# A change to a kernel

A Trainium2 kernel in raw Bass. Each change is traced through the code before it is run; then its result is given, and at the end why.

## The inputs

From the reference program:

~~~python
D_MODEL = 1024
BATCH = 1
SEQ = 1024
DEPTH = 1
ATT_HEADS = 8
ATT_HEAD_DIM = 64
ATT_WIDTH = ATT_HEADS * ATT_HEAD_DIM
Q_BLOCK = 128
CONV_WIDTH = 512
CONV_TAPS = 31
SC_WIDTH = 512
SC_TAPS = 3
N_BRANCH = 3
_IN_SIZES = (ATT_WIDTH, ATT_WIDTH, ATT_WIDTH, ATT_HEADS,
             CONV_WIDTH, CONV_WIDTH, SC_WIDTH, SC_WIDTH, SC_WIDTH)
IN_COLS = sum(_IN_SIZES)
IN_SPLITS = [sum(_IN_SIZES[:i + 1]) for i in range(len(_IN_SIZES) - 1)]
N_EXPERTS = 32
N_GROUPS = 8
EXPERTS_PER_GROUP = N_EXPERTS // N_GROUPS
TOP_K = 2
EXPERT_FF = 512
DISPATCH_BLOCK = 256
DEEPNORM_ALPHA = (2 * DEPTH) ** 0.25
DEEPNORM_BETA = (8 * DEPTH) ** -0.25
LN_EPS = 1e-5
kernel_name = "fox_conformer_shortconv_grouped_moe_deepnorm"
_drawn_inputs = setup_inputs
def setup_inputs(seed: int = 0) -> dict:
    key = jax.random.key(seed)
    ks = jax.random.split(key, 24)
    f32 = jnp.float32
    L, D = DEPTH, D_MODEL
    nrm = lambda k, shape: jax.random.normal(k, shape, f32)
    x = nrm(ks[0], (BATCH, SEQ, D))
    w_in = nrm(ks[1], (L, D, IN_COLS)) * D ** -0.5
    b_forget = 3.0 + 0.1 * nrm(ks[2], (L, ATT_HEADS))
    conv_w = nrm(ks[3], (L, CONV_TAPS, CONV_WIDTH)) * CONV_TAPS ** -0.5
    conv_b = 0.02 * nrm(ks[4], (L, CONV_WIDTH))
    conv_ln_g = 1.0 + 0.02 * nrm(ks[5], (L, CONV_WIDTH))
    conv_ln_b = 0.02 * nrm(ks[6], (L, CONV_WIDTH))
    sc_w = nrm(ks[7], (L, SC_TAPS, SC_WIDTH)) * SC_TAPS ** -0.5
    w_branch = nrm(ks[8], (L, N_BRANCH, ATT_WIDTH, D)) * (ATT_WIDTH ** -0.5 * DEEPNORM_BETA)
    w_gate = nrm(ks[9], (L, N_BRANCH, D, D)) * D ** -0.5
    b_gate = 0.02 * nrm(ks[10], (L, N_BRANCH, D))
    w_out = nrm(ks[11], (L, D, D)) * (D ** -0.5 * DEEPNORM_BETA)
    ln1_g = 1.0 + 0.02 * nrm(ks[12], (L, D))
    ln1_b = 0.02 * nrm(ks[13], (L, D))
    w_up = nrm(ks[14], (L, N_EXPERTS, D, 2 * EXPERT_FF)) * D ** -0.5
    w_down = nrm(ks[15], (L, N_EXPERTS, EXPERT_FF, D)) * (EXPERT_FF ** -0.5 * DEEPNORM_BETA)
    ln2_g = 1.0 + 0.02 * nrm(ks[16], (L, D))
    ln2_b = 0.02 * nrm(ks[17], (L, D))
    w_router = nrm(ks[18], (D, N_EXPERTS)) * D ** -0.5
    b_router = 0.01 * nrm(ks[19], (N_EXPERTS,))
    return {"x": x, "w_in": w_in, "b_forget": b_forget, "conv_w": conv_w,
            "conv_b": conv_b, "conv_ln_g": conv_ln_g, "conv_ln_b": conv_ln_b,
            "sc_w": sc_w, "w_branch": w_branch, "w_gate": w_gate, "b_gate": b_gate,
            "w_out": w_out, "ln1_g": ln1_g, "ln1_b": ln1_b, "w_up": w_up,
            "w_down": w_down, "ln2_g": ln2_g, "ln2_b": ln2_b,
            "w_router": w_router, "b_router": b_router}
def setup_inputs(seed=0):
    import zlib
    import numpy as np
    out = dict(_drawn_inputs(seed))
    spreads = {}
    factors = {'b_forget': 34.808,
     'conv_b': 3.859,
     'conv_ln_g': 4.329,
     'conv_ln_b': 7.729,
     'b_gate': 5.446,
     'ln2_g': 8.203,
     'ln2_b': 8.23}
    for name, (base, spread) in spreads.items():
        noise = np.random.default_rng([zlib.crc32(name.encode()), seed]).standard_normal(out[name].shape)
        drawn = base * np.exp(spread * noise) if base else spread * noise
        out[name] = __import__('jax').numpy.asarray(drawn.astype(out[name].dtype))
    for name, factor in factors.items():
        out[name] = (out[name] * factor).astype(out[name].dtype)
    return out
~~~

## The kernel

This version passes the check below. Parts that the changes do not touch are left out, as marked.

~~~python
import numpy as np
import concourse.bass as bass
from concourse import mybir
from contextlib import ExitStack
FP32 = mybir.dt.float32
FP32R = mybir.dt.float32r
BF16 = mybir.dt.bfloat16
I32 = mybir.dt.int32
ALU = mybir.AluOpType
ACT = mybir.ActivationFunctionType
AX = mybir.AxisListType
P = 128
SEQ = 1024
D = 1024
KT = D // P
TT = SEQ // P
HALF = 512
HEADS, DH = 8, 64
W = 512
CT = W // P
# ... lines 21 to 25 left out
KC = 4
# ... lines 27 to 33 left out
ROWS = ROW_BGATE + NBR * D // W
NE, NG, EPG, TOPK = 32, 8, 4, 2
FF = 512
NBLK = NE + (SEQ * TOPK) // P
NB1 = NBLK + 1
# ... lines 39 to 45 stand in the diff
KB = 1024
PASSES = 3
CONV_LINKS = CTAPS + STAPS
LN_D = 5
KINDS = ("g", "a", "c", "h", "b", "q", "k", "v")
COL = dict(g=G0, a=A0, c=C0, h=H0, b=B0, q=Q0, k=K0, v=V0)
# ... lines 52 to 56 left out
ORDER = (7, 0, 6, 1, 5, 2, 4, 3)
PAIRED = {2: 0, 3: 1, 6: 2, 7: 3}
# ... lines 59 to 65 left out
def program(nc, x, w_in, b_forget, conv_w, conv_b, conv_ln_g, conv_ln_b, sc_w,
# ... lines 67 to 70 left out
    def at(name, shape, dtype, kb):
        return nc.alloc_sbuf_tensor_at(name, shape, dtype, offset=base + int(kb * KB))
    def sem(name):
        return ctx.enter_context(nc.semaphore(name))
    with ctx:
# ... lines 76 to 78 left out
        x_raw = at("x_raw", [P, TT, D], FP32, 64)
# ... lines 80 to 109 left out
        pt_hi = [at("pt_hi0", [P, TT, 2 * P], FP32R, 112), at("pt_hi1", [P, KC, 2 * P], FP32R, 177)]
        pt_lo = [at("pt_lo0", [P, TT, 2 * P], FP32R, 120), at("pt_lo1", [P, KC, 2 * P], FP32R, 181)]
        prob = [at("prob0", [P, SEQ], FP32, 173), at("prob1", [P, HALF], FP32, 128)]
# ... lines 113 to 120 left out
        rmax = at("rmax", [P, 2], FP32, 206.25)
# ... lines 122 to 171 left out
        gates = at("gates", [P, TOPK, TT], FP32, 125.5)
        dest_i = at("dest_i", [P, TOPK, TT], I32, 125.75)
# ... lines 174 to 186 stand in the diff
        row_i = at("row_i", [P, 1], I32, 203.90625)
        e_hi = at("e_hi", [P, RSPL, D], FP32R, 0)
        e_lo = at("e_lo", [P, RSPL, D], FP32R, 24)
        xg = at("xg", [P, D], FP32, 48)
        xe_hi = at("xe_hi", [P, KT, P], FP32R, 52)
        xe_lo = at("xe_lo", [P, KT, P], FP32R, 56)
# ... lines 193 to 202 stand in the diff
        zsq = at("zsq", [P, D], FP32, 160)
        zst = at("zst", [P, TT, 16], FP32, 164)
        lng2 = at("lng2", [P, D], FP32, 124)
        lnb2 = at("lnb2", [P, D], FP32, 128)
# ... lines 207 to 213 left out
        z_d = nc.dram_tensor("z_d", [SEQ, D], FP32, kind="Internal").ap()
        rows_in, wf_in, forget_out = sem("rows_in"), sem("wf_in"), sem("forget_out")
        consts, pads, xt_t, xt_h, xt_l = sem("consts"), sem("pads"), sem("xt_t"), sem("xt_h"), sem("xt_l")
        cols_t, cols_ok, wf_h, wf_l, f_mm, f_act, f_dve = (sem(n) for n in (
            "cols_t", "cols_ok", "wf_h", "wf_l", "f_mm", "f_act", "f_dve"))
        raw_in = [sem(f"raw_in{i}") for i in range(RING)]
        hi_ok = sem("hi_ok")
        lo_ok = sem("lo_ok")
        w_used = sem("w_used")
        evac = [sem("evac0"), sem("evac1")]
        conv_chain = sem("conv_chain")
        sc_out, conv_out, conv_in, sc_in = sem("sc_out"), sem("conv_out"), sem("conv_in"), sem("sc_in")
        first_out, qkv_out = sem("first_out"), sem("qkv_out")
        qk_in, v_in, aug_in = sem("qk_in"), sem("v_in"), [sem("aug_in0"), sem("aug_in1")]
# ... lines 228 to 234 stand in the diff
        wo_in = [sem(f"wo_in{i}") for i in range(3)]
        wo_h, wo_l, par6_in, xres_in = sem("wo_h"), sem("wo_l"), sem("par6_in"), [sem("xres_in0"), sem("xres_in1")]
        ms_h, ms_l, y_mm, y1_ok, ln6, x1_ok, x1_out = (sem(n) for n in (
            "ms_h", "ms_l", "y_mm", "y1_ok", "ln6", "x1_ok", "x1_out"))
        rt_t1, rt_c, rt_mm, lg_ok = (sem(n) for n in ("rt_t1", "rt_c", "rt_mm", "lg_ok"))
        r_const, r_chain, r_exp, r_sel, r_cnt, r_vals, r_tab, r_done = (sem(n) for n in (
            "r_const", "r_chain", "r_exp", "r_sel", "r_cnt", "r_vals", "r_tab", "r_done"))
# ... lines 242 to 253 stand in the diff
        passed = sem("passed")
        block = ctx.enter_context(nc.Block())
        def flat(b, n=2):
# ... lines 257 to 262 stand in the diff
            return flat(0) if n % 2 == 0 else ps[:, 2, :]
        def o_bank(j):
# ... lines 265 to 271 left out
        def attended(n):
            return 4 * (n // TT) + PAIRED[n % TT]
        def nkeys(r):
            return 2 * (r // 2) + 2
# ... lines 276 to 282 stand in the diff
                    j = c // NCH
                    src = w_in[0, half * KC * P:(half + 1) * KC * P, j * P + COL[kind]:(j + 1) * P + COL[kind]]
                elif c < CC:
                    m, half = (c - CB) // 2, c % 2
                    src = w_gate[0, 1 + m // KT, half * KC * P:(half + 1) * KC * P, m % KT * P:(m % KT + 1) * P]
                else:
                    kind, j, half = STREAM[c - CC]
                    if kind == "g":
                        src = w_gate[0, 0, half * KC * P:(half + 1) * KC * P, j * P:(j + 1) * P]
                    else:
                        src = w_branch[0, j // KT, :, j % KT * P:(j % KT + 1) * P]
                sp.wait_ge(lo_ok, c + 1)
                sp.dma_start(w_raw[:, c % RING], src.rearrange("(k p) n -> p k n", p=P)).then_inc(raw_in[c % RING], 16)
            def load_qk(h):
                i, u = h // 2, h % 2
                if h >= 1:
                    sp.wait_ge(qk_l, 2 * h)
# ... lines 300 to 349 left out
            for c in range(CC + 4, CE + 6):
                if c < CE:
                    raw(c)
                if c == CC + 6:
                    sp.wait_ge(o_ok, 4 * HEADS)
                    sp.wait_ge(conv_out, 16 * CT)
# ... lines 356 to 368 left out
            sp.dma_start(w_rt[:], w_router.rearrange("(k p) n -> p k n", p=P)).then_inc(par6_in, 16)
            sp.dma_start(b_rt[:], b_router.partition_broadcast(P)).then_inc(par6_in, 16)
# ... lines 371 to 380 stand in the diff
            for t in range(TT):
                if t + 2 < TT:
                    sp.wait_ge(y1_ok, t + 1)
                    sp.dma_start(x_res[t % 2][:], x[0, (t + 2) * P:(t + 3) * P, :]).then_inc(xres_in[t % 2], 16)
# ... lines 385 to 418 stand in the diff
            for u in range(4):
                sp.wait_ge(out_dma[u], 16 * TT // 4)
        @block.gpsimd
        def _(pool):
# ... lines 423 to 435 left out
            def store_qkv(i):
                done = first_out if i == 0 else qkv_out
                for s, ok in ((0, evac[1]), (1, evac[0]), (2, evac[1])):
                    pool.wait_ge(ok, i * (len(KINDS) // 2) + (4 if s == 0 else 5))
                    pool.dma_start(qkv_d[s, i * P:(i + 1) * P, :], qkv[:, s * CT + i, :]).then_inc(done, 16)
            def split_qk(h):
                u = h % 2
                pool.wait_ge(qk_h, 3 * h + 2)
                nc.gpsimd.tensor_tensor(k_two[u][DH:P, :], k_raw[DH:P, :], k_two[u][DH:P, :], ALU.subtract).then_inc(qk_l, 1)
                nc.gpsimd.tensor_tensor(q_low[u][0:DH, :], q_raw[0:DH, :], q_dup[u][0:DH, :], ALU.subtract).then_inc(qk_l, 1)
# ... lines 446 to 453 left out
            for i in range(CT):
                if i == 3:
                    pool.wait_ge(f_dve, 6)
                    for side, row, src in ((0, 0, f_hi), (0, 1, f_lo), (0, 2, fc), (0, 3, fc),
                                           (1, 0, fe), (1, 1, fe), (1, 2, f_hi), (1, 3, f_lo)):
                        pool.dma_start(forget_d[:, side, row, :], src[:]).then_inc(forget_out, 16)
# ... lines 460 to 462 left out
                store_qkv(i)
                pool.wait_ge(conv_chain, (i + 1) * CONV_LINKS)
# ... lines 465 to 476 stand in the diff
            def steps(dst, pattern, base, channel_multiplier):
                nc.gpsimd.iota(dst, pattern, base=base, channel_multiplier=channel_multiplier,
# ... lines 479 to 490 left out
            with nc.gpsimd.Fori(0, TT) as t:
                pool.wait_ge(x1_ok, t + 1)
                pool.wait_ge(z_init, 16 * t)
                pool.sem_inc(passed, 1)
                nc.gpsimd.tensor_scalar(x1_scaled[:], x1[:], ALPHA, None, ALU.mult).then_inc(x1s_ok, 1)
                pool.wait_ge(x1s_ok, t + 1)
                pool.dma_start(z_d[bass.ds(t * P, P), :], x1_scaled[:]).then_inc(z_init, 16)
            def gather(b):
                if not isinstance(b, int) or b > 0:
                    pool.wait_ge(xg_in, 16 * b)
                    pool.sem_inc(passed, 1)
                nc.gpsimd.tensor_copy(tok_i[:], tok_tab[:, bass.ds(b, 1)]).then_inc(tok_ok, 1)
                pool.wait_ge(tok_ok, b + 1)
                pool.wait_ge(tx_ok, b + 1)
                pool.sem_inc(passed, 1)
# ... lines 506 to 508 left out
            def scatter(b1):
                if not isinstance(b1, int):
                    pool.wait_ge(ye_out, 16 * (b1 - 1))
# ... lines 512 to 520 left out
            pool.wait_ge(y_mm, TT)
            pool.wait_ge(r_tab, 1)
# ... lines 523 to 525 left out
            pool.wait_ge(r_done, 1)
            tail = nc.gpsimd.value_load(tail_i[0:1, 0:1], min_val=NE - 3, max_val=NBLK - 3)
            for b in range(3):
                gather(b)
            pool.wait_ge(z_init, 16 * TT)
# ... lines 531 to 539 left out
        def _(pe):
# ... lines 541 to 549 left out
            pe.sem_inc(w_used, RING)
            pe.sem_inc(e_used, RSPL)
            pe.sem_inc(tx_ok, 1)
            pe.wait_ge(consts, 6)
# ... lines 554 to 560 stand in the diff
            def in_mm(c, cut):
# ... lines 562 to 580 left out
            for i in range(CT):
                for c in range(NCH):
# ... lines 583 to 585 left out
                    if c % 2 == 0:
                        pe.wait_ge(evac[tile % 2], i * (len(KINDS) // 2) + tile // 2 + 1)
                    pe.wait_ge(lo_ok, i * NCH + c + 1 + RING)
                    in_mm(i * NCH + c, HALVES).then_inc(w_used, 1)
                    if i == 0 and c == 7:
                        pe.wait_ge(wf_l, 1)
                        product(lambda h, n: ps[0:HEADS, 6 + h, :],
                                [(lambda k, w=w: w[:, k, :], lambda k, a, b, v=v: v[:, k, a:b])
                                 for w, v in ((wf_hi, xt_hi), (wf_hi, xt_lo), (wf_lo, xt_hi))],
# ... lines 595 to 601 stand in the diff
                    pe.wait_ge(aug_in[u], 32 * (head // 2 + 1))
                if n >= 2:
                    pe.wait_ge(exp_ok, n - 1)
                else:
                    pe.wait_ge(evac[n], 1 + CT * len(KINDS) // 2)
                out = s_bank(n)
                cut = [(h, a, min(a + HALF, nk)) for h, a in enumerate(range(0, nk, HALF))]
                product(lambda h, w: out[:, h * HALF:h * HALF + w],
                        [(lambda k, q=q: q[u][:, m0:m0 + P], lambda k, a, e, v=v: v[u][:, a:e])
                         for q, v in ((q_dup, k_two), (q_low, k_aug))],
                        [0], cut, True, [h for h, _, _ in cut if h != m0 // HALF])
                nc.tensor.matmul(out[:, m0:nk], ident_b[:], mask_b[:, 0:nk - m0],
                                 start=False, stop=True).then_inc(s_ok, 1)
            def transpose_p(n):
                pe.wait_ge(norm_ok, n + 1)
# ... lines 617 to 628 stand in the diff
                    pe.wait_ge(v_l, 2 * (n // (2 * TT)) + 2)
                for k in range(nk):
                    v = v_two[:, k, 2 * u:2 * u + 2, :].rearrange("p b d -> p (b d)")
                    for s, p in enumerate((pt_hi, pt_lo)):
                        last = nc.tensor.matmul(o_bank(j), v, p[n % 2][:, k, :], start=k == 0 and s == 0, stop=k == nk - 1 and s == 1)
                last.then_inc(o_ok, 1)
# ... lines 635 to 730 left out
            def project(t, k0, k1):
# ... lines 732 to 742 left out
                if k1 == KT:
                    last.then_inc(y_mm, 1)
# ... lines 745 to 774 left out
            for k in range(TOPK):
                for t in range(TT):
                    last = nc.tensor.matmul(ps[:, 7, 0:2 * NB1], by_rank[:, k, t, :], vals[:, k, t].rearrange("p c b -> p (c b)"),
# ... lines 778 to 784 stand in the diff
                        last = nc.tensor.matmul(ps[:, banks + h, :], st[:, s, :], w[:, s0 % RSPL, h * HALF:(h + 1) * HALF],
                                                start=s == 0 and m == 0, stop=s == nk - 1 and m == PASSES - 1)
                last.then_inc(e_used, 1)
            def transpose_x(b):
                pe.wait_ge(xg_in, 16 * (b + 1))
                for k in range(KT):
                    last = nc.tensor.transpose(tiles(4)[:, k, :], xg[:, k * P:(k + 1) * P], ident[:])
                last.then_inc(tx_ok, 1)
            def transpose_h(b):
                pe.wait_ge(hid_ok, b + 1)
# ... lines 795 to 812 stand in the diff
                        transpose_x(b + 1)
# ... lines 814 to 827 stand in the diff
            act.sem_inc(ye_ok, 1)
            act.sem_inc(evac[0], 1)
            def take_out(i, tile):
                kind, b = KINDS[tile], 2 * (tile % 2)
# ... lines 832 to 842 left out
                ins.then_inc(evac[tile % 2], 1)
            def split_w(c):
                act.wait_ge(raw_in[c % RING], 16 * (c // RING + 1))
                act.wait_ge(w_used, c + 1)
                nc.scalar.activation(w_hi[:, c % RING], w_raw[:, c % RING], ACT.Copy).then_inc(hi_ok, 1)
            def split_x_in(t):
                act.wait_ge(xt_t, t + 1)
                nc.scalar.activation(xt_hi[:, :, t * P:(t + 1) * P], tiles(x_bank(t)), ACT.Copy).then_inc(xt_h, 1)
            def forget(part):
                if part == 0:
                    act.wait_ge(f_mm, 1)
                    nc.scalar.activation(fz[:], flat(6)[0:HEADS, :], ACT.Identity, bias=bf[:]).then_inc(f_act, 1)
# ... lines 855 to 863 left out
            def split_qk(h, part):
# ... lines 865 to 869 left out
                if part == 0:
                    nc.scalar.activation(q_dup[u][:], q_raw[:], ACT.Copy).then_inc(qk_h, 1)
                elif part == 1:
                    nc.scalar.activation(k_two[u][:], k_raw[:], ACT.Copy).then_inc(qk_h, 1)
                else:
                    nc.scalar.activation(k_aug[u][0:DH, :], k_raw[0:DH, :], ACT.Copy).then_inc(qk_h, 1)
# ... lines 876 to 881 left out
            for c in range(2, CB + 2):
                split_w(c)
                if c == 4:
                    act.wait_ge(wf_in, 32)
                    nc.scalar.activation(wf_hi[:], wf_raw[:], ACT.Copy).then_inc(wf_h, 1)
# ... lines 887 to 890 left out
                if c in (50, 52, 54):
                    if c == 50:
# ... lines 893 to 899 stand in the diff
                nc.scalar.activation(prob[n % 2][:, 0:cut], s_bank(n)[:, 0:cut], ACT.Exp,
                                     bias=rmax[:, n % 2:n % 2 + 1], accum_out=rsum[:, n % 2:n % 2 + 1]).then_inc(exp_ok, 1)
            def split_pt(n):
                r = ORDER[n % TT]
# ... lines 904 to 910 stand in the diff
                act.wait_ge(o_ok, j + 1)
                if j >= 2:
                    act.wait_ge(o_sum, j - 1)
                nc.scalar.activation(o_half[u * DH:(u + 1) * DH, j % 2, :], o_bank(j)[(1 - u) * DH:(2 - u) * DH, :], ACT.Copy).then_inc(o_up, 1)
            def split_v(i, half):
# ... lines 916 to 918 left out
                nc.scalar.activation(v_two[:, half * KC:(half + 1) * KC, 0:4:3, :],
                                     tiles(4)[:, KC:2 * KC, :].rearrange("p k (u d) -> p k u d", d=DH), ACT.Copy).then_inc(v_h, 1)
# ... lines 921 to 972 left out
            for p, (kind, j, half) in enumerate(STREAM):
# ... lines 974 to 996 left out
                if j == 5:
                    act.wait_ge(ln_act, TT)
                    for k in range(CT):
                        nc.scalar.activation(cv_hi[:, k], conv[:, k], ACT.Copy).then_inc(br_h, 1)
                if KT <= j < 2 * KT:
                    split_wo(j - KT)
                if KT + 2 <= j < KT + 2 + CT:
                    if j == KT + 2:
                        act.wait_ge(sc_in, 16)
                    nc.scalar.activation(br_hi[:, j - KT - 2], sc_raw[:, j - KT - 2], ACT.Copy).then_inc(br_h, 1)
            def split_ms(t):
                if t >= 2:
                    act.wait_ge(y_mm, t - 1)
                nc.scalar.activation(ms_hi[t % 2][:], merged[:, :, t * P:(t + 1) * P], ACT.Copy, scale=0.5).then_inc(ms_h, 1)
# ... lines 1011 to 1013 left out
            def copy_x1t(t):
# ... lines 1015 to 1017 left out
                nc.scalar.activation(x1t[:], tiles(4), ACT.Copy).then_inc(rt_c, 1)
# ... lines 1019 to 1024 left out
                    split_ms(t + 2)
                copy_x1t(t)
# ... lines 1027 to 1039 stand in the diff
            def silu(b, n_up):
                act.wait_ge(e_used, n_up + RSPL)
                nc.scalar.activation(sil[:], ps[:, 1, :], ACT.Silu).then_inc(sil_ok, 1)
            def split_h(b):
                act.wait_ge(th_ok, b + 1)
# ... lines 1045 to 1051 stand in the diff
                for s in range(XT):
                    split(b, s)
                    if s == 3 and (not isinstance(b, int) or b > 1):
                        result(b - 1)
                    if s == 7:
                        split_h(b - 1)
                silu(b, UPT + (b - 1) * XT + UPT)
# ... lines 1059 to 1084 stand in the diff
                act.wait_ge(z_mean, t + 1)
                nc.scalar.activation(zsq[:], zin[:, t, :], ACT.Square, bias=st[:, 1:2], accum_out=st[:, 2:3]).then_inc(z_var, 1)
                act.wait_ge(z_var, t + 1)
                nc.scalar.activation(st[:, 3:4], st[:, 2:3], ACT.Sqrt, scale=1.0 / D, bias=eps[:]).then_inc(std9, 1)
        @block.vector
        def _(dve):
# ... lines 1091 to 1100 left out
                    dve.wait_ge(self.s, self.start + self.n)
            dve.sem_inc(lo_ok, RING)
# ... lines 1103 to 1109 stand in the diff
                nc.vector.tensor_tensor(xt_lo[:, :, rows_], tiles(x_bank(t)), xt_hi[:, :, rows_], ALU.subtract).then_inc(xt_l, 1)
            def columns():
                dve.wait_ge(wf_h, 1)
                nc.vector.tensor_tensor(wf_lo[:], wf_raw[:], wf_hi[:], ALU.subtract).then_inc(wf_l, 1)
# ... lines 1114 to 1118 left out
            def take_out(i, tile, link):
# ... lines 1120 to 1123 left out
                if kind == "a":
                    dve.wait_ge(evac[0], i * 4 + 2)
                    nc.vector.tensor_tensor(upad[:, CTAPS - 1:], flat(b), sg[:], ALU.mult).then_inc(evac[tile % 2], 1)
                    dve.wait_ge(evac[1], i * 4 + 2)
                elif kind == "h":
                    dve.wait_ge(evac[0], i * 4 + 3)
                    nc.vector.tensor_tensor(hpad[:, STAPS - 1:], flat(b), cbuf[:], ALU.mult).then_inc(evac[tile % 2], 1)
                    dve.wait_ge(evac[1], i * 4 + 3)
# ... lines 1132 to 1134 left out
                else:
                    dve.wait_ge(sc_out, 16 * i + 16)
                    nc.vector.tensor_tensor(sc1[:], flat(b), scacc[:], ALU.mult).then_inc(evac[tile % 2], 1)
            def split_w(c):
                dve.wait_ge(hi_ok, c + 1)
                nc.vector.tensor_tensor(w_lo[:, c % RING], w_raw[:, c % RING], w_hi[:, c % RING], ALU.subtract).then_inc(lo_ok, 1)
# ... lines 1141 to 1158 left out
            for i in range(CT):
# ... lines 1160 to 1162 left out
                for c in range(2 if i == 0 else 0, NCH):
# ... lines 1164 to 1170 left out
                    if c >= 5:
                        for j in taps[:3]:
                            if j == 0:
                                link(nc.vector.tensor_scalar(dst, upad[:, 0:SEQ], col(ROW_CONVW, i), col(ROW_CONVB, i), ALU.mult, ALU.add))
                            else:
                                link(nc.vector.scalar_tensor_tensor(dst, upad[:, j:j + SEQ], col(ROW_CONVW + j, i), dst, ALU.mult, ALU.add))
                        taps = taps[3:]
                assert not taps and link.n == CONV_LINKS
            split_w(CB)
# ... lines 1180 to 1198 stand in the diff
                nc.vector.tensor_tensor(v_two[:, rows_, 1:3, :], tiles(4)[:, KC:2 * KC, :].rearrange("p k (u d) -> p k u d", d=DH),
                                        v_two[:, rows_, 0:4:3, :], ALU.subtract).then_inc(v_l, 1)
            def output(n):
                head, r, j = n // TT, ORDER[n % TT], attended(n)
                u = head % 2
                part = slice(u * DH, (u + 1) * DH)
                dve.wait_ge(o_up, j + 1)
# ... lines 1206 to 1208 left out
                nc.vector.tensor_tensor(o_att[part, head // 2, a:a + 2 * P], o_bank(j)[part, :], o_half[part, j % 2, :], ALU.add).then_inc(o_sum, 1)
# ... lines 1210 to 1223 left out
            def split_wo(k):
                dve.wait_ge(wo_h, k + 1)
                nc.vector.tensor_tensor(wo_lo[:, k, :], wo_raw[:, k % 3, :], wo_hi[:, k, :], ALU.subtract).then_inc(wo_l, 1)
# ... lines 1227 to 1375 left out
            count, extra, upto, diff, start, inc32, lowb, eb = (ev[:, j, :] for j in range(8))
# ... lines 1377 to 1399 left out
            link(V.scalar_tensor_tensor(rank_f[:], blk_f[:], -float(P), dest_f[:], ALU.mult, ALU.add))
            for k in range(TOPK):
                link(V.tensor_tensor(by_rank[:, k], iota_p[:].unsqueeze(1).to_broadcast([P, TT, P]), wide(rank_f[:, k, :], P), ALU.is_equal))
                link(V.tensor_tensor(by_blk[:, k], biota[:].unsqueeze(1).to_broadcast([P, TT, NB1]), wide(blk_f[:, k, :], NB1), ALU.is_equal))
# ... lines 1404 to 1409 stand in the diff
            link(V.tensor_tensor(bmap[:], wide(biota[:, 0:NBLK], NE), inc32.unsqueeze(1).to_broadcast([P, NBLK, NE]), ALU.is_ge))
            link(V.tensor_reduce(rt_u[:].rearrange("p t e -> p (t e)")[:, 0:NBLK], bmap[:], AX.X, ALU.add))
            link(V.scalar_tensor_tensor(rt_t[:].rearrange("p t e -> p (t e)")[:, 0:NBLK], biota[:, 0:NBLK], float(NE), biota[:, 0:NBLK], ALU.is_lt, ALU.mult))
            link(V.tensor_tensor(rt_u[:].rearrange("p t e -> p (t e)")[:, 0:NBLK], rt_u[:].rearrange("p t e -> p (t e)")[:, 0:NBLK],
                                 rt_t[:].rearrange("p t e -> p (t e)")[:, 0:NBLK], ALU.add))
            link(V.tensor_scalar(expert_i[:], rt_u[:].rearrange("p t e -> p (t e)")[:, 0:NBLK], float(NE - 1), None, ALU.min))
            dve.wait_ge(r_tab, 1)
            tab = ps[:, 7, 0:2 * NB1].rearrange("p (c b) -> p c b", c=2)
            link(V.tensor_scalar(tok_tab[:], tab[:, 0, :], float(NO_TOK), None, ALU.add))
            link(V.tensor_copy(gate_tab[:], tab[:, 1, :]))
# ... lines 1420 to 1430 stand in the diff
            def hidden(b):
                dve.wait_ge(sil_ok, b + 1)
                nc.vector.tensor_tensor(hid[:], ps[:, 0, :], sil[:], ALU.mult).then_inc(hid_ok, 1)
            def split_h(b):
                dve.wait_ge(ht_h, b + 1)
# ... lines 1436 to 1456 stand in the diff
            for t in range(TT):
                st, z = zst[:, t, :], zout[:, t % 4, :]
# ... lines 1459 to 1464 left out
                nc.vector.scalar_tensor_tensor(z, z, st[:, 4:5], lnb2[:], ALU.mult, ALU.add).then_inc(out_ok, 1)
# ... lines 1466 to 1476 left out
~~~

## The check

Each version is built for the chip and then run in the instruction-level simulator with its race detector on. The run must end, and the outputs must be finite and agree with the reference within bounds. A version can fail by a data race, a semaphore race, a deadlock, NaN or inf, wrong values, a read of memory that it has not written, or a refusal by the build. The simulator fills memory that was never written with NaN and refuses most reads of bytes that still belong to an earlier tile. The race detector takes semaphore waits and drains, with what follows from them, as order. Queue order serves between TensorE's matmuls and transposes, except in the row-tile case below; on another engine it does not order a compute instruction's write after an earlier compute instruction's read, whatever the distance. It also counts as data races, when nothing orders them, two engines on one PSUM bank and 32-partition quadrant, reads included; two matmuls from different row tiles of one tiling mode into one bank and quadrant; and two Pool instructions in which different Q7 cores both read or both write the same 16 partitions, the cores being counted from each operand's start partition. A wait on an engine's compute instruction covers its earlier compute instructions. Most reads of SBUF or PSUM bytes last written under another tensor's name are refused, padding included.

## Change 1, to the kernel above

~~~diff
--- before.py
+++ after.py
@@ -39,7 +39,10 @@
 NO_TOK = 4 * SEQ
 UPT, DNT = D // P, FF // P
 XT = UPT + DNT
-RRAW, RSPL = 12, 6
+RSPL = 6
+RING_KB = (80, 88, 96, 104, 144, 152, 160, 168, 176, 184, 192, 132, 116, 64)
+RRAW = len(RING_KB)
+STATIC = NE - 1
 ALPHA = 2.0 ** 0.25
 EPS = 1e-5
 MASKED = -1e30
@@ -174,13 +177,14 @@
         blk_i = at("blk_i", [P, TOPK, TT], I32, 126)
         blk_f = at("blk_f", [P, TOPK, TT], FP32, 126.25)
         rank_f = at("rank_f", [P, TOPK, TT], FP32, 126.5)
-        bmap = at("bmap", [P, NBLK, NE], FP32, 127)
+        bmap = at("bmap", [P, NBLK, NE], FP32, 56)
         by_rank = at("by_rank", [P, TOPK, TT, P], FP32, 48)
         by_blk = at("by_blk", [P, TOPK, TT, NB1], FP32, 56)
         vals = at("vals", [P, TOPK, TT, 2, NB1], FP32, 133)
         expert_i = at("expert_i", [P, NBLK], I32, 203)
         last_i = at("last_i", [P, 1], I32, 203.1875)
         tail_i = at("tail_i", [P, 1], I32, 203.9375)
+        turn_i = at("turn_i", [P, 1], I32, 203.96875)
         tok_tab = at("tok_tab", [P, NB1], I32, 203.21875)
         gate_tab = at("gate_tab", [P, NB1], FP32, 203.65625)
         tok_i = at("tok_i", [P, 1], I32, 203.875)
@@ -193,10 +197,9 @@
         ht_hi = at("ht_hi", [P, DNT, P], FP32R, 60)
         ht_lo = at("ht_lo", [P, DNT, P], FP32R, 62)
         ye = at("ye", [P, D], FP32, 76)
-        e_first = at("e_first", [P, UPT, D], FP32, 80)
         sil = at("sil", [P, FF], FP32, 112)
         hid = at("hid", [P, FF], FP32, 114)
-        e_raw = at("e_raw", [P, RRAW, D], FP32, 144)
+        e_raw = [at(f"e_raw{i}", [P, 2, D], FP32, kb) for i, kb in enumerate(RING_KB)]
         x1_scaled = at("x1_scaled", [P, D], FP32, 76)
         zin = at("zin", [P, TT, D], FP32, 80)
         zout = at("zout", [P, 4, D], FP32, 144)
@@ -228,7 +231,7 @@
         qk_h, qk_l = sem("qk_h"), sem("qk_l")
         v_t, v_h, v_l = sem("v_t"), sem("v_h"), sem("v_l")
         s_ok, max_ok, exp_ok, inv_ok, norm_ok = sem("s_ok"), sem("max_ok"), sem("exp_ok"), sem("inv_ok"), sem("norm_ok")
-        t_ok, pt_h, pt_l, o_ok, o_up, o_sum = sem("t_ok"), sem("pt_h"), sem("pt_l"), sem("o_ok"), sem("o_up"), sem("o_sum")
+        t_ok, pt_h, pt_l, o_ok, o_up, o_sum, p_zero = sem("t_ok"), sem("pt_h"), sem("pt_l"), sem("o_ok"), sem("o_up"), sem("o_sum"), sem("p_zero")
         g_mm, tanh_ok, gate_out, gate_in = sem("g_mm"), sem("tanh_ok"), [sem("gate_out0"), sem("gate_out1")], [sem("gate_in0"), sem("gate_in1")]
         ln_t, ln_copy, ln_stats, ln_dve, ln_t2, ln_act = (sem(n) for n in ("ln_t", "ln_copy", "ln_stats", "ln_dve", "ln_t2", "ln_act"))
         br_h, br_l, gate_ok, merge_ok, merge_chain = sem("br_h"), sem("br_l"), sem("gate_ok"), sem("merge_ok"), sem("merge_chain")
@@ -242,12 +245,11 @@
         eraw_in = [sem(f"eraw_in{i}") for i in range(RRAW)]
         e_h, e_used = sem("e_h"), sem("e_used")
         e_all = sem("e_all")
-        first_in = [sem(f"first_in{s}") for s in range(UPT)]
+        tile_in = [sem(f"tile_in{t}") for t in range(TT)]
         xg_zero, tok_ok, row_ok, xg_in = sem("xg_zero"), sem("tok_ok"), sem("row_ok"), sem("xg_in")
         tx_ok, xe_h, xe_l, sil_ok, hid_ok = sem("tx_ok"), sem("xe_h"), sem("xe_l"), sem("sil_ok"), sem("hid_ok")
         th_ok, ht_h, ht_l, ye_ok, ye_out = sem("th_ok"), sem("ht_h"), sem("ht_l"), sem("ye_ok"), sem("ye_out")
         par9_in, x1s_ok, z_init = sem("par9_in"), sem("x1s_ok"), sem("z_init")
-        z_in = [sem(f"z_in{t}") for t in range(TT)]
         z_sum, z_mean, z_var, ln9 = sem("z_sum"), sem("z_mean"), sem("z_var"), sem("ln9")
         out_ok, out_dma = sem("out_ok"), [sem(f"out_dma{u}") for u in range(4)]
         std3, std6, std9 = sem("std3"), sem("std6"), sem("std9")
@@ -257,6 +259,19 @@
             return ps[:, b:b + n, :].rearrange("p a b -> p (a b)")
         def tiles(b, n=2):
             return ps[:, b:b + n, :].rearrange("p a (k n) -> p (a k) n", n=P)
+        def item(b, s):
+            return XT * b - DNT + s
+        def raw_slot(b, s):
+            return item(b, s) // 2 % RRAW if isinstance(b, int) else item(STATIC, s) // 2 % RRAW
+        def raw_count(b, s):
+            if isinstance(b, int) and b <= STATIC:
+                return item(b, s) // 2 // RRAW + 1
+            return b - RTURN
+        RTURN = STATIC - raw_count(STATIC, 0)
+        for _s in range(XT):
+            assert raw_count(STATIC, _s) == STATIC - RTURN
+        def ntiles(r):
+            return r + 1
         def x_bank(t):
             return (0, 2, 4, 6, 2, 4, 6, 2)[t]
         def s_bank(n):
@@ -276,7 +291,7 @@
         @block.sync
         def _(sp):
             def load_x(t):
-                sp.dma_start(x_raw[:, t, :], x[0, t * P:(t + 1) * P, :]).then_inc(first_in[t], 16)
+                sp.dma_start(x_raw[:, t, :], x[0, t * P:(t + 1) * P, :]).then_inc(tile_in[t], 16)
             def raw(c):
                 if c < CB:
                     kind, half = KINDS[c % NCH // 2], c % 2
@@ -371,10 +386,15 @@
             sp.wait_ge(w_used, POS["b", 2 * KT - 1, 0] + 1 + RING)
             sp.dma_start(lng1[:], ln1_g[0].partition_broadcast(P)).then_inc(par6_in, 16)
             sp.dma_start(lnb1[:], ln1_b[0].partition_broadcast(P)).then_inc(par6_in, 16)
-            def load(n, s0, src):
-                if not isinstance(n, int) or n >= RRAW:
-                    sp.wait_ge(e_all, n + 1)
-                sp.dma_start(e_raw[:, s0, :], src).then_inc(eraw_in[s0], 16)
+            def fetch(k):
+                b, i = (0, k) if k < UPT // 2 else ((k + 2) // 6, (k + 2) % 6)
+                if k >= RRAW:
+                    sp.wait_ge(e_all, 2 * (k - RRAW + 1))
+                if i < UPT // 2:
+                    src = w_up[0, b, 2 * i * P:2 * (i + 1) * P, :]
+                else:
+                    src = w_down[0, b - 1, (2 * i - UPT) * P:(2 * i + 2 - UPT) * P, :]
+                sp.dma_start(e_raw[k % RRAW][:], src.rearrange("(k p) n -> p k n", p=P)).then_inc(eraw_in[k % RRAW], 16)
             for t in range(2):
                 sp.dma_start(x_res[t][:], x[0, t * P:(t + 1) * P, :]).then_inc(xres_in[t], 16)
             sp.wait_ge(merge_ok, NBR * KT)
@@ -385,34 +405,38 @@
                 sp.wait_ge(x1_ok, t + 1)
                 sp.dma_start(x1_d[t * P:(t + 1) * P, :], x1[:]).then_inc(x1_out, 16)
                 if t < XT // 2:
-                    for s in (2 * t, 2 * t + 1):
-                        load(s, s, w_up[0, 1, s * P:(s + 1) * P, :] if s < UPT else w_down[0, 0, (s - UPT) * P:(s - UPT + 1) * P, :])
+                    fetch(UPT // 2 + t)
             sp.wait_ge(ms_l, 2 * TT)
-            for s in range(UPT):
-                sp.dma_start(e_first[:, s, :], w_up[0, 0, s * P:(s + 1) * P, :]).then_inc(first_in[s], 16)
+            for k in range(UPT // 2):
+                fetch(k)
+            sp.wait_ge(y_mm, TT)
+            fetch(10)
+            sp.wait_ge(r_tab, 1)
+            fetch(11)
             sp.wait_ge(r_done, 1)
+            fetch(12)
+            fetch(13)
+            sp.dma_start(lng2[:], ln2_g[0].partition_broadcast(P)).then_inc(par9_in, 16)
+            sp.dma_start(lnb2[:], ln2_b[0].partition_broadcast(P)).then_inc(par9_in, 16)
+            for k in range(RRAW, item(STATIC, 0) // 2):
+                fetch(k)
             last_b = nc.sync.value_load(last_i[0:1, 0:1], min_val=NE - 1, max_val=NBLK - 1)
-            def load_step(b, n0):
+            def fetch_of(b, s, slot, src):
+                sp.wait_ge(e_all, b * XT + s)
+                sp.dma_start(e_raw[slot][:], src.rearrange("a (k p) n -> p (a k) n", p=P)).then_inc(eraw_in[slot], 16)
+            with nc.sync.Fori(STATIC, last_b + 1) as b:
                 up_e = nc.sync.value_load(expert_i[0:1, bass.ds(b, 1)], min_val=0, max_val=NE - 1)
                 dn_e = nc.sync.value_load(expert_i[0:1, bass.ds(b - 1, 1)], min_val=0, max_val=NE - 1)
-                for s in range(XT):
-                    if s < UPT:
-                        src = w_up[0, bass.ds(up_e, 1), s * P:(s + 1) * P, :]
-                    else:
-                        src = w_down[0, bass.ds(dn_e, 1), (s - UPT) * P:(s - UPT + 1) * P, :]
-                    load(n0 + s, s, src.rearrange("a p n -> (a p) n"))
-            load_step(2, XT)
-            sp.dma_start(lng2[:], ln2_g[0].partition_broadcast(P)).then_inc(par9_in, 16)
-            sp.dma_start(lnb2[:], ln2_b[0].partition_broadcast(P)).then_inc(par9_in, 16)
-            with nc.sync.Fori(3, last_b + 1) as b:
-                load_step(b, (b - 1) * XT)
+                for s in range(0, UPT, 2):
+                    fetch_of(b - 1, s, raw_slot(b, s), w_up[0, bass.ds(up_e, 1), s * P:(s + 2) * P, :])
+                for s in range(0, DNT, 2):
+                    fetch_of(b - 1, UPT + s, raw_slot(b, UPT + s), w_down[0, bass.ds(dn_e, 1), s * P:(s + 2) * P, :])
             last_e = nc.sync.value_load(expert_i[0:1, bass.ds(last_b, 1)], min_val=0, max_val=NE - 1)
-            for s in range(DNT):
-                src = w_down[0, bass.ds(last_e, 1), s * P:(s + 1) * P, :]
-                load(last_b * XT + s, s, src.rearrange("a p n -> (a p) n"))
+            for s in range(0, DNT, 2):
+                fetch_of(last_b, s, raw_slot(last_b, s), w_down[0, bass.ds(last_e, 1), s * P:(s + 2) * P, :])
             sp.wait_ge(ye_out, 16 * (last_b + 1))
             for t in range(TT):
-                sp.dma_start(zin[:, t, :], z_d[t * P:(t + 1) * P, :]).then_inc(z_in[t], 16)
+                sp.dma_start(zin[:, t, :], z_d[t * P:(t + 1) * P, :]).then_inc(tile_in[t], 16)
             for t in range(TT):
                 sp.wait_ge(out_ok, t + 1)
                 sp.dma_start(out[0, t * P:(t + 1) * P, :], zout[:, t % 4, :]).then_inc(out_dma[t % 4], 16)
@@ -465,12 +489,32 @@
                 pool.dma_start(conv_d[i * P:(i + 1) * P, :], conv[:, i, :]).then_inc(conv_out, 16)
             pool.wait_ge(qkv_out, 16 * 3 * (CT - 1))
             load_aug(1)
+            def clear_p(n, done):
+                r = ORDER[n % TT]
+                for i, p in enumerate((pt_hi, pt_lo)):
+                    if done + i:
+                        pool.wait_ge(p_zero, done + i)
+                    nc.gpsimd.memset(p[n % 2][:, r + 1, 0:P].bitcast(FP32), 0.0).then_inc(p_zero, 1)
+            pool.wait_ge(conv_out, 16 * CT)
+            pool.wait_ge(evac[0], 1 + CT * len(KINDS) // 2)
+            pool.wait_ge(qk_l, 2)
+            for i, n in enumerate((2, 5, 1)):
+                clear_p(n, 2 * i)
             for n in range(STEPS):
+                if n % TT == 2 and n > TT:
+                    pool.wait_ge(o_ok, attended(n - 3) + 1)
+                    pool.wait_ge(qk_l, 2 * (n // TT + 1))
+                    clear_p(n - 1, 4 + 4 * (n // TT))
+                if n % TT == 5:
+                    pool.wait_ge(o_ok, attended(n - 3) + 1)
+                    pool.wait_ge(qk_l, 2 * min(n // TT + 2, HEADS))
+                    clear_p(n + 1, 6 + 4 * (n // TT))
                 if n % TT == 0 and 2 <= n // TT + 1 < HEADS:
                     load_aug(n // TT + 1)
                 if n % 4 == 1 and n >= 4:
                     store_gate(n // 4 - 1)
                 if n % TT == 3 and n // TT + 1 < HEADS:
+                    pool.wait_ge(p_zero, 6 + 4 * (n // TT))
                     split_qk(n // TT + 1)
             store_gate(GT - 1)
             pool.wait_ge(wo_l, KT)
@@ -554,7 +598,7 @@
             def transpose_in(t):
                 if t >= 4:
                     pe.wait_ge(xt_l, (2, 3, 4, 5)[t - 4])
-                pe.wait_ge(first_in[t], 16)
+                pe.wait_ge(tile_in[t], 16)
                 for k in range(KT):
                     last = nc.tensor.transpose(tiles(x_bank(t))[:, k, :], x_raw[:, t, k * P:(k + 1) * P], ident[:])
                 last.then_inc(xt_t, 1)
@@ -595,7 +639,7 @@
                                 range(KT), HALVES, True, (0, 1)).then_inc(f_mm, 1)
             def scores(n):
                 head, r = n // TT, ORDER[n % TT]
-                u, nk, m0 = head % 2, nkeys(r) * P, r * P
+                u, nk, m0 = head % 2, ntiles(r) * P, r * P
                 if n % TT == 0:
                     pe.wait_ge(qk_h, 3 * (head + 1))
                     pe.wait_ge(qk_l, 2 * (head + 1))
@@ -617,12 +661,13 @@
                 pe.wait_ge(pt_l, n + 1)
                 if n % (2 * TT) in (0, 2):
                     pe.wait_ge(v_l, 2 * (n // (2 * TT)) + n % (2 * TT) // 2 + 1)
-                for k in range(nkeys(ORDER[n % TT])):
+                for k in range(ntiles(ORDER[n % TT])):
                     last = nc.tensor.transpose(tiles(4)[:, k, :], prob[n % 2][:, k * P:(k + 1) * P], ident[:])
                 last.then_inc(t_ok, 1)
             def attend(n):
                 u, j, nk = n // TT % 2, attended(n), nkeys(ORDER[n % TT])
                 pe.wait_ge(pt_l, n + 2)
+                pe.wait_ge(p_zero, 4 * (n // TT) + (4, 6, 8, 8)[PAIRED[n % TT]])
                 if j >= 1:
                     pe.wait_ge(o_sum, j)
                 if n % (2 * TT) == 2:
@@ -778,7 +823,7 @@
                                             start=k == 0 and t == 0, stop=k == TOPK - 1 and t == TT - 1)
             last.then_inc(r_tab, 1)
             def weights(n, s0, stat, s, banks, nk):
-                pe.wait_ge(e_all, RRAW - UPT + n + 1)
+                pe.wait_ge(e_all, n + 1)
                 sh, sl = stat
                 for m, (st, w) in enumerate(((sh, e_hi), (sh, e_lo), (sl, e_hi))):
                     for h in range(2):
@@ -795,18 +840,10 @@
                 for k in range(DNT):
                     last = nc.tensor.transpose(ps[:, 6, k * P:(k + 1) * P], hid[:, k * P:(k + 1) * P], ident[:])
                 last.then_inc(th_ok, 1)
-            pe.wait_ge(r_done, 1)
-            last_b = nc.tensor.value_load(last_i[0:1, 0:1], min_val=NE - 1, max_val=NBLK - 1)
-            transpose_x(0)
-            pe.wait_ge(xe_l, 1)
-            for s in range(UPT):
-                weights(s, s, (xe_hi, xe_lo), s, 0, UPT)
-            transpose_x(1)
-            with nc.tensor.Fori(1, last_b + 1) as b:
+            def expert_step(b):
                 pe.wait_ge(xe_l, b + 1)
                 pe.wait_ge(hid_ok, b)
                 for s in range(XT):
-                    n = UPT + (b - 1) * XT + s
                     if s == UPT // 2:
                         transpose_h(b - 1)
                     if s == UPT:
@@ -814,14 +851,24 @@
                         pe.wait_ge(ht_l, b)
                         pe.wait_ge(ye_ok, b)
                     if s < UPT:
-                        weights(n, UPT + s, (xe_hi, xe_lo), s, 0, UPT)
+                        weights(item(b, s), UPT + s, (xe_hi, xe_lo), s, 0, UPT)
                     else:
-                        weights(n, UPT + s, (ht_hi, ht_lo), s - UPT, 2, DNT)
+                        weights(item(b, s), UPT + s, (ht_hi, ht_lo), s - UPT, 2, DNT)
+            transpose_x(0)
+            pe.wait_ge(xe_l, 1)
+            for s in range(UPT):
+                weights(s, s, (xe_hi, xe_lo), s, 0, UPT)
+            transpose_x(1)
+            for b in range(1, STATIC):
+                expert_step(b)
+            last_b = nc.tensor.value_load(last_i[0:1, 0:1], min_val=NE - 1, max_val=NBLK - 1)
+            with nc.tensor.Fori(STATIC, last_b + 1) as b:
+                expert_step(b)
             transpose_h(last_b)
             pe.wait_ge(ht_l, last_b + 1)
             pe.wait_ge(ye_ok, last_b + 1)
             for s in range(DNT):
-                weights(UPT + last_b * XT + s, UPT + s, (ht_hi, ht_lo), s, 2, DNT)
+                weights(item(last_b + 1, s), UPT + s, (ht_hi, ht_lo), s, 2, DNT)
         @block.scalar
         def _(act):
             act.sem_inc(tanh_ok, 2)
@@ -893,7 +940,7 @@
                         act.wait_ge(forget_out, 128)
                     split_qk(0, (c - 50) // 2)
             def exponential(n):
-                cut = nkeys(ORDER[n % TT]) * P
+                cut = ntiles(ORDER[n % TT]) * P
                 act.wait_ge(max_ok, n + 1)
                 if n == 1:
                     act.wait_ge(sc_out, 16 * CT + 16)
@@ -904,7 +951,7 @@
                 act.wait_ge(t_ok, n + 1)
                 if n == 0:
                     act.wait_ge(conv_out, 16 * CT)
-                nc.scalar.activation(pt_hi[n % 2][:, 0:nkeys(r), (r % 2) * P:(r % 2 + 1) * P], tiles(4)[:, 0:nkeys(r), :],
+                nc.scalar.activation(pt_hi[n % 2][:, 0:ntiles(r), (r % 2) * P:(r % 2 + 1) * P], tiles(4)[:, 0:ntiles(r), :],
                                      ACT.Copy).then_inc(pt_h, 1)
             def output(n):
                 u, j = n // TT % 2, attended(n)
@@ -1027,13 +1074,14 @@
             act.wait_ge(r_exp, 1)
             nc.scalar.activation(prb[:], rt_t[:], ACT.Exp).then_inc(r_exp, 1)
             def split_first(s):
-                act.wait_ge(first_in[s], 32)
+                act.wait_ge(eraw_in[s // 2], 16)
                 act.wait_ge(e_used, s + 1)
-                nc.scalar.activation(e_hi[:, s % RSPL, :], e_first[:, s, :], ACT.Copy).then_inc(e_h, 1)
-            def split(b, s):
-                act.wait_ge(eraw_in[s], 16 * b)
-                act.wait_ge(e_used, UPT + (b - 1) * XT + s + 1)
-                nc.scalar.activation(e_hi[:, (UPT + s) % RSPL, :], e_raw[:, s, :], ACT.Copy).then_inc(e_h, 1)
+                nc.scalar.activation(e_hi[:, s % RSPL, :], e_raw[s // 2][:, s % 2, :], ACT.Copy).then_inc(e_h, 1)
+            def split(b, s, count=None):
+                r = raw_slot(b, s)
+                act.wait_ge(eraw_in[r], 16 * (raw_count(b, s) if count is None else count))
+                act.wait_ge(e_used, item(b, s) + 1)
+                nc.scalar.activation(e_hi[:, (UPT + s) % RSPL, :], e_raw[r][:, s % 2, :], ACT.Copy).then_inc(e_h, 1)
             def split_x(b):
                 act.wait_ge(tx_ok, b + 2)
                 nc.scalar.activation(xe_hi[:], tiles(4), ACT.Copy).then_inc(xe_h, 1)
@@ -1045,7 +1093,7 @@
                 nc.scalar.activation(ht_hi[:], tiles(6, 1), ACT.Copy).then_inc(ht_h, 1)
             def result(b1, extra=0):
                 act.wait_ge(e_used, UPT + b1 * XT + RSPL - extra)
-                if not isinstance(b1, int):
+                if not isinstance(b1, int) or b1 > 1:
                     act.wait_ge(ye_out, 16 * (b1 - 1))
                 nc.scalar.activation(ye[:], flat(2), ACT.Copy, scale=gate_tab[:, bass.ds(b1 - 1, 1)]).then_inc(ye_ok, 1)
             def step(b):
@@ -1059,26 +1107,28 @@
                 split_x(b + 1)
             for s in range(4):
                 split_first(s)
-            act.wait_ge(r_done, 1)
-            tail = nc.scalar.value_load(tail_i[0:1, 0:1], min_val=NE - 3, max_val=NBLK - 3)
             split_x(0)
             for s in range(4, UPT):
                 split_first(s)
             silu(0, UPT)
             split_x(1)
-            step(1)
-            act.wait_ge(z_init, 16 * TT)
-            step(2)
-            with nc.scalar.Fori(3, tail + 3) as b:
+            act.wait_ge(r_done, 1)
+            for b in range(1, STATIC):
+                if b == 2:
+                    act.wait_ge(z_init, 16 * TT)
                 step(b)
+            tail = nc.scalar.value_load(tail_i[0:1, 0:1], min_val=NE - 3, max_val=NBLK - 3)
+            with nc.scalar.Fori(STATIC, tail + 3) as b:
+                step(b)
+            turn = nc.scalar.value_load(turn_i[0:1, 0:1], min_val=raw_count(NE, 0), max_val=raw_count(NBLK, 0))
             for s in range(DNT):
-                split(tail + 3, s)
+                split(tail + 3, s, turn)
             result(tail + 2)
             split_h(tail + 2)
             result(tail + 3, UPT)
             for t in range(TT):
                 st = zst[:, t, :]
-                act.wait_ge(z_in[t], 16)
+                act.wait_ge(tile_in[t], 32)
                 nc.scalar.activation(zsq[:], zin[:, t, :], ACT.Copy, accum_out=st[:, 0:1]).then_inc(z_sum, 1)
                 act.wait_ge(z_sum, t + 1)
                 nc.scalar.activation(st[:, 1:2], st[:, 0:1], ACT.Copy, scale=-1.0 / D).then_inc(z_mean, 1)
@@ -1103,7 +1153,6 @@
             dve.sem_inc(evac[1], 1)
             dve.sem_inc(sc_out, 16)
             dve.sem_inc(pt_l, 1)
-            dve.sem_inc(e_all, RRAW - UPT)
             def split_x_in(t):
                 dve.wait_ge(xt_h, t + 1)
                 rows_ = slice(t * P, (t + 1) * P)
@@ -1180,19 +1229,19 @@
             split_w(CB + 1)
             def maximum(n):
                 dve.wait_ge(s_ok, n + 1)
-                nc.vector.tensor_reduce(rmax[:, n % 2:n % 2 + 1], s_bank(n)[:, 0:nkeys(ORDER[n % TT]) * P], AX.X, ALU.max,
+                nc.vector.tensor_reduce(rmax[:, n % 2:n % 2 + 1], s_bank(n)[:, 0:ntiles(ORDER[n % TT]) * P], AX.X, ALU.max,
                                         negate=True).then_inc(max_ok, 1)
             def normalize(n):
                 dve.wait_ge(exp_ok, n + 1)
                 nc.vector.reciprocal(rinv[:, n % 2:n % 2 + 1], rsum[:, n % 2:n % 2 + 1]).then_inc(inv_ok, 1)
                 dve.wait_ge(inv_ok, n + 1)
-                cut = prob[n % 2][:, 0:nkeys(ORDER[n % TT]) * P]
+                cut = prob[n % 2][:, 0:ntiles(ORDER[n % TT]) * P]
                 nc.vector.tensor_scalar(cut, cut, rinv[:, n % 2:n % 2 + 1], None, ALU.mult).then_inc(norm_ok, 1)
             def split_pt(n):
                 r = ORDER[n % TT]
                 dve.wait_ge(pt_h, n + 1)
-                cut = (slice(None), slice(0, nkeys(r)), slice((r % 2) * P, (r % 2 + 1) * P))
-                nc.vector.tensor_tensor(pt_lo[n % 2][cut], tiles(4)[:, 0:nkeys(r), :], pt_hi[n % 2][cut], ALU.subtract).then_inc(pt_l, 1)
+                cut = (slice(None), slice(0, ntiles(r)), slice((r % 2) * P, (r % 2 + 1) * P))
+                nc.vector.tensor_tensor(pt_lo[n % 2][cut], tiles(4)[:, 0:ntiles(r), :], pt_hi[n % 2][cut], ALU.subtract).then_inc(pt_l, 1)
             def split_v(i, half):
                 dve.wait_ge(v_h, 2 * i + 2 - half)
                 rows_ = slice(half * KC, (half + 1) * KC)
@@ -1404,6 +1453,7 @@
                 for c, v in enumerate((tokm[:], gates[:, k, :])):
                     link(V.tensor_tensor(vals[:, k, :, c, :], by_blk[:, k], wide(v, NB1), ALU.mult))
             dve.sem_inc(r_vals, 1)
+            link(V.tensor_scalar(turn_i[:], upto[:, NE - 1:NE], float(NE - RTURN), None, ALU.add))
             link(V.tensor_scalar(inc32, upto, float(NE), None, ALU.add))
             dve.wait_ge(x1_out, 16 * TT)
             dve.wait_ge(x1s_ok, TT)
@@ -1420,11 +1470,11 @@
             dve.sem_inc(r_done, 1)
             def split_first(s):
                 dve.wait_ge(e_h, s + 1)
-                nc.vector.tensor_tensor(e_lo[:, s % RSPL, :], e_first[:, s, :], e_hi[:, s % RSPL, :], ALU.subtract).then_inc(e_all, 1)
-            def split(n, s):
-                dve.wait_ge(e_h, UPT + n + 1)
+                nc.vector.tensor_tensor(e_lo[:, s % RSPL, :], e_raw[s // 2][:, s % 2, :], e_hi[:, s % RSPL, :], ALU.subtract).then_inc(e_all, 1)
+            def split(b, s):
+                dve.wait_ge(e_h, item(b, s) + 1)
                 sp_ = (UPT + s) % RSPL
-                nc.vector.tensor_tensor(e_lo[:, sp_, :], e_raw[:, s, :], e_hi[:, sp_, :], ALU.subtract).then_inc(e_all, 1)
+                nc.vector.tensor_tensor(e_lo[:, sp_, :], e_raw[raw_slot(b, s)][:, s % 2, :], e_hi[:, sp_, :], ALU.subtract).then_inc(e_all, 1)
             def split_x(b):
                 dve.wait_ge(xe_h, b + 1)
                 nc.vector.tensor_tensor(xe_lo[:], tiles(4), xe_hi[:], ALU.subtract).then_inc(xe_l, 1)
@@ -1436,21 +1486,25 @@
                 nc.vector.tensor_tensor(ht_lo[:], tiles(6, 1), ht_hi[:], ALU.subtract).then_inc(ht_l, 1)
             for s in range(4):
                 split_first(s)
-            last_b = nc.vector.value_load(last_i[0:1, 0:1], min_val=NE - 1, max_val=NBLK - 1)
             split_x(0)
             for s in range(4, UPT):
                 split_first(s)
             hidden(0)
             split_x(1)
-            with nc.vector.Fori(1, last_b + 1) as b:
+            def step(b):
                 for s in range(XT):
-                    split((b - 1) * XT + s, s)
+                    split(b, s)
                     if s == 7:
                         split_h(b - 1)
                 hidden(b)
                 split_x(b + 1)
+            for b in range(1, STATIC):
+                step(b)
+            last_b = nc.vector.value_load(last_i[0:1, 0:1], min_val=NE - 1, max_val=NBLK - 1)
+            with nc.vector.Fori(STATIC, last_b + 1) as b:
+                step(b)
             for s in range(DNT):
-                split(last_b * XT + s, s)
+                split(last_b + 1, s)
             split_h(last_b)
             link = Chain(ln9)
             dve.wait_ge(par9_in, 32)
~~~

### Trace

**Step 1. Hunks in order.**
- Constants: 14 ring slots of 8 KiB at the `RING_KB` addresses, `STATIC = 31`.
- Allocations: `bmap` moves from 127 to 56, `turn_i` is new, `e_first` goes, and `e_raw` becomes a list of [P, 2, D].
- Semaphores: `p_zero` and `tile_in` are new; `first_in` and `z_in` go.
- Helpers: `item`, `raw_slot`, `raw_count`, `RTURN`, `ntiles`.
- SP: `load_x` uses `tile_in`. `fetch` and `fetch_of` replace the loads. `lng2`/`lnb2` load right after `r_done`.
- Pool: `clear_p` and its waits.
- PE: scores and transposes use `ntiles`. `attend` waits on `p_zero`. `weights` drops its offset. Steps 1 to 30 are unrolled.
- ACT and DVE: `ntiles` cuts, new slots and counts, `turn`, static steps.

**Step 2. Item and fetch numbering.** `item(b, s) = 12b - 4 + s`, so item(1,0) = 8, which is fetch 4. `fetch(4)`: (k+2)//6 = 1, i = 0, giving `w_up[0,1]`. `fetch(9)`: b = 1, i = 5, giving `w_down[0,0]` rows 256 to 511. `fetch(183)`: b = 30, i = 5. item(31,0) = 368, so the static range stops at 184. Does block b use expert b? `expert_i` adds `biota` where it is below 32, and for b < 32 no `inc32 = upto + 32` is reached; yes.

**Step 3. Static ring reuse.** `fetch(14)` overwrites slot 0 after `e_all >= 2`, when DVE has split items 0 and 1. Each such split waited on `e_h`, so the ACT reads are behind it too. `fetch(183)` waits for 340, past items 338 and 339 of fetch 169. Every slot semaphore has one DMA in flight, since the reader waited for the full count before `e_all` rose.

**Step 4. Dynamic ring.** At b = 31, fetches 184 to 189 land in slots 2 to 7. `raw_count` gives 184//14 + 1 = 14, and so does 189, so `RTURN` = 17. At b = 32 the count is 15. Does the fixed slot lose data there? `e_all >= 31*12 + s` = 372 + s, and the old occupant needs 370 + s. At b = 31 the wait is 360 + s against 342 + s. Could it hang? For b = 32, s = 10 the wait is 382, items through item(32,1), whose fetch went out at s = 0. It cannot.

**Step 5. Tail.** The last fetches use slots 2 and 3 and wait for `last_b*12 + s`. ACT waits for `16*turn`. With last_b = 31 + u the needed count is 31 + u + 1 - 17 = u + 15, and `turn_i = upto[NE-1] + 32 - 17` equals it. The bounds are 15 and 31 (NBLK = 48). The computation of `last_i` is left out, but `inc32` uses the same `upto`. `turn_i` sits 32 bytes past `tail_i`; what starts above it is left out.

**Step 6. Split slots and PE counts.** (12b - 4 + s) % 6 equals (8 + s) % 6, so `e_hi` slots agree on all engines. `e_used` starts at 6 and item n waits for n + 1. `weights` waits for `e_all >= n + 1`, matching the removed `dve.sem_inc(e_all, RRAW - UPT)`. The final items are 12*last_b + 8 + s on PE, ACT and DVE alike.

**Step 7. Removed `r_done` waits.** PE now begins with `transpose_x(0)`, which waits for `xg_in >= 16`. Pool issues that gather after `pool.wait_ge(r_done, 1)`, so PE's `last_i` read and its PSUM writes stay behind DVE's table work. ACT's `split_x(0)` waits on PE's `tx_ok`, and its own `r_done` wait precedes `gate_tab`, `tail_i` and `turn_i`. `ye` shares 76 with `x1_scaled`; the `z_init` wait still stands before `step(2)`. `result(2)` and later wait on `ye_out` through `b1 > 1`.

**Step 8. Space.** Slot 11 is 132 to 140, over `vals` (133 to 139.125); its fetch follows `r_tab`, after PE's last read of `vals`. Old `bmap` reached 133 and would have collided. At 56 to 62 it covers `by_blk`, read earlier by DVE under the chain, and `xe_lo`/`ht_hi`, written only after `r_done`. Slots 12 and 13 follow `r_done`. Other buffers at 192 to 200, 116 to 124 and 64 to 72 are left out. `zin` over slots 0 to 3 follows the last `ye_out`.

**Step 9. `tile_in`.** x gives 16, z gives 32. ACT waits for 32, PE for 16, and the z load comes long after.

**Step 10. Attention tiles.** For even r the tile r + 1 is skipped, but `attend` still reads it through `nkeys`. The stale left halves are: buffer 0 tile 7 (r=6) and tile 5 (r=4); buffer 1 tile 1 (r=0) and tile 3 (r=2). The first clears, n = 2, 5, 1, cover tiles 7, 3 and 1. Tile 7 and tile 3 left halves are never written again: r = 6 stops at tile 6 and r = 2 at tile 2. Tile 5 is refilled by r = 6 in each head and cleared at pool n%8 = 5 after `o_ok >= attended(n-3)+1`; for n = 5 that is 1, the attend of (7,6). Tile 1 is refilled by r = 2 and cleared at n = 10 after `o_ok >= 4`. Both hi and lo are cleared. ACT and DVE write other bytes meanwhile.

**Step 11. `p_zero` values.** Initial clears give 6, n = 5 gives 8, n = 10 gives 10, n = 13 gives 12. `attend` waits for 4, 6, 8, 8, then 8, 10, 12, 12: each covers its clear. The next overwrite of a cleared tile lies behind an attend that waited for it, through the PE's later `t_ok`.

**Step 12. Pool cores and deadlock.** `k_two[u][DH:P]` starts at partition 64, so its cores differ from the memset's. The `qk_l` wait precedes each memset after a split; `p_zero >= 6 + 4h` precedes each split in the loop over `STEPS`. At n = 13, `qk_l >= 6` is met by the split at n = 11; at n = 61 the `min` holds it to 16. Pool n = 5 waits for attend(2), which needs only `p_zero` 4. The loop order of PE and ACT is left out, but no printed wait closes a cycle.

**Step 13. First clears.** They write 119 to 120, 127 to 128, and parts of 177 to 185 earlier than ACT and DVE did. `conv_out` and `evac[0] >= 17` stand in front; the former owners of 177 to 185 are left out.

**Step 14. Operands.** The memset goes to SBUF through a `bitcast(FP32)` view of the same FP32R tensor. Zero is exact in either form; the Trainium skill does not say whether a builder checks the producer dtype. The mask matmul is now always 128 wide, and for r = 4 the cut (1, 512, 640) agrees with m0//HALF = 1. `"a (k p) n -> p (a k) n"` groups a size-1 axis.

**Step 15. Weighing.** No printed line gives a fault. The riskiest new accesses are the early `clear_p` writes, closed by `conv_out` and `evac[0]` as far as shown, and the fixed-slot refetch, closed by `sp.wait_ge(e_all, b * XT + s)`. The forecast is a pass; the remaining doubt lies in hidden buffers and the bitcast memset.

Verdict before the run: it passes the check (chance of passing: 77 in 100).

### Result

The version passed the check. It also gave the right result on a Trainium2 chip.

## Why change 1 passed

A near version failed with a data race:

~~~text
RaceCondition: Single-core race (core 0)
WRITE(e_raw11_193) without proper synchronization with prior op READ(bmap_160) which is DVE instruction #838, but this WRITE is only synchronized with DVE instructions through #834. The current op is SDMA packets on HWDGE queue of SP (qSPDynamicHW) engines 0,1,2,3,4,5,6,7,8,9,10,11,12,13,14,15 (#249 on engine 0).
Prior Instruction I-15008 : DVE TensorReduce wait:S[r_chain]>=75 out=[dt.float32@rt_u_146_set:[[256, 128], [1, 48]]] in=[dt.float32@bmap_160_set:[[1536, 128], [32, 48], [1, 32]]] op=AluOpType.add axis=AxisListType.X  update:S[r_chain]++1
[cut]
~~~

From that version to this one:

~~~diff
--- before.py
+++ after.py
@@ -178,5 +178,5 @@
         blk_f = at("blk_f", [P, TOPK, TT], FP32, 126.25)
         rank_f = at("rank_f", [P, TOPK, TT], FP32, 126.5)
-        bmap = at("bmap", [P, NBLK, NE], FP32, 127)
+        bmap = at("bmap", [P, NBLK, NE], FP32, 56)
         by_rank = at("by_rank", [P, TOPK, TT, P], FP32, 48)
         by_blk = at("by_blk", [P, TOPK, TT, NB1], FP32, 56)
~~~

Ring slot 11 lies at 132 to 140 KiB, and `fetch(11)` writes it after only `sp.wait_ge(r_tab, 1)`. PE raises `r_tab` after its last table matmul, so that wait covers PE's reads of `vals` (133 to 139.125). It does not cover the DVE work placed after `dve.sem_inc(r_vals, 1)`: `turn_i`, `inc32`, the write of `bmap` and its `V.tensor_reduce`. DVE itself waits for `r_tab` only after those.

`bmap` holds 48 × 32 × 4 = 6144 bytes per partition. At 127 it reaches 133 and shares 1 KiB with slot 11. The near version's message names exactly that pair: the SP DMA writing `e_raw11` against the `TensorReduce` reading `bmap`, DVE #838, with order only through #834.

The line that keeps this version right is `bmap = at("bmap", [P, NBLK, NE], FP32, 56)`. It occupies 56 to 62, outside every ring slot. `by_rank`, which PE may still read, ends at 56. `by_blk` below it was consumed by the DVE products that form `vals`. `xe_lo` and `ht_hi` come there only after `r_done`.

The deciding rule comes from the check and the message: a DMA write needs semaphore waits or drains, with what follows from them, to order it after every earlier compute instruction that reads its bytes. The kernel's addresses and waits supply the rest.

The trace in hindsight. The forecast was right. Step 8 decided it: "Old `bmap` reached 133 and would have collided" is the near version's fault, and the step also names what lies at 56 to 62. It did not spell out that `r_tab` leaves the DVE reduce unordered.

Step 13 is false in "They write 119 to 120, 127 to 128": each clear covers `0:P` of 2P columns, 512 bytes, so 119 to 119.5 and 127 to 127.5. The other recounted numbers hold.

Steps 5, 8, 12 and 13 left neighbours, former owners or loop order to lines left out. Step 14 left the bitcast memset open. The pass settles these for the check, and the chip run gave the right result.

To carry over. When a prefetch ring takes over scratch space, compare each slot's byte range with every scratch tensor. Check that the semaphore before the fetch covers the last reader on each engine: a PE increment covers the DVE work that PE waited for, not DVE instructions issued after it.
